# A change to a kernel

A Trainium2 kernel in raw Bass. Each change is traced through the code before it is run; then its result is given, and at the end why.

## The inputs

From the reference program:

~~~python
D_MODEL = 1024
BATCH = 1
SEQ = 256
DEPTH = 2
N_MEM = 256
BLOCK = 128
ROPE_THETA = 10000.0
EPS = 1e-6
NEG = -1e30
MAX_POS_OFFSET = 1024
A_HEADS = 8
A_KV_HEADS = 2
A_GROUP = A_HEADS // A_KV_HEADS
A_HD = 64
A_WINDOW = 128
B_HEADS = 8
B_Q_LORA = 384
B_KV_LORA = 256
B_NOPE = 64
B_ROPE = 32
B_V = 64
C_PATTERNS = ((128, 1), (512, 4), (2048, 16))
N_C_GROUPS = len(C_PATTERNS)
C_HEADS = 8
C_HD = 64
M_HEADS = 4
M_HD = 128
N_BRANCH = 4
BRANCH_W = 512
D_FF = 4 * D_MODEL
IN_SIZES = ((A_HEADS * A_HD, A_KV_HEADS * A_HD, A_KV_HEADS * A_HD, B_Q_LORA, B_KV_LORA, B_ROPE)
            + (C_HEADS * C_HD,) * (3 * N_C_GROUPS)
            + (M_HEADS * M_HD, N_BRANCH * D_MODEL))
N_IN = sum(IN_SIZES)
IN_SPLITS = tuple(int(s) for s in np.cumsum(IN_SIZES)[:-1])
kernel_name = 'hybrid_gated_swa_mla_dilated_mem_block'
_drawn_inputs = setup_inputs
def setup_inputs(seed: int = 0) -> dict:
    key = jax.random.key(seed)
    ks = jax.random.split(key, 32)
    f32 = jnp.float32
    L = DEPTH
    D = D_MODEL
    def nrm(k, shape, scale):
        return jax.random.normal(k, shape, f32) * scale
    def gain(k, shape):
        return 1.0 + 0.1 * jax.random.normal(k, shape, f32)
    x = nrm(ks[0], (BATCH, SEQ, D), 1.0)
    mem = nrm(ks[1], (BATCH, N_MEM, D), 1.0)
    offsets = jax.random.randint(ks[2], (BATCH, 1), 0, MAX_POS_OFFSET, dtype=jnp.int32)
    positions = (offsets + jnp.arange(SEQ, dtype=jnp.int32)[None, :]).astype(jnp.int32)
    return {
        'x': x,
        'mem': mem,
        'positions': positions,
        'g_mix': gain(ks[3], (L, D)),
        'w_in': nrm(ks[4], (L, D, N_IN), D ** -0.5),
        'b_gate': nrm(ks[5], (L, N_BRANCH * D), 0.1),
        'a_qn': gain(ks[6], (L, A_HD)),
        'a_kn': gain(ks[7], (L, A_HD)),
        'a_sink': nrm(ks[8], (L, A_HEADS), 0.5),
        'b_qa_norm': gain(ks[9], (L, B_Q_LORA)),
        'b_kva_norm': gain(ks[10], (L, B_KV_LORA)),
        'b_w_uq': nrm(ks[11], (L, B_Q_LORA, B_HEADS * (B_NOPE + B_ROPE)), B_Q_LORA ** -0.5),
        'b_w_ukv': nrm(ks[12], (L, B_KV_LORA, B_HEADS * (B_NOPE + B_V)), B_KV_LORA ** -0.5),
        'b_qn': gain(ks[13], (L, B_NOPE + B_ROPE)),
        'b_kn': gain(ks[14], (L, B_NOPE + B_ROPE)),
        'c_qn': gain(ks[15], (L, N_C_GROUPS, C_HD)),
        'c_kn': gain(ks[16], (L, N_C_GROUPS, C_HD)),
        'm_g_mem': gain(ks[17], (L, D)),
        'm_w_kv': nrm(ks[18], (L, D, 2 * M_HEADS * M_HD), D ** -0.5),
        'm_qn': gain(ks[19], (L, M_HD)),
        'm_kn': gain(ks[20], (L, M_HD)),
        'w_branch': nrm(ks[21], (L, N_BRANCH, BRANCH_W, D), BRANCH_W ** -0.5),
        'w_out': nrm(ks[22], (L, D, D), D ** -0.5),
        'g_mlp': gain(ks[23], (L, D)),
        'w_up': nrm(ks[24], (L, D, D_FF), D ** -0.5),
        'w_down': nrm(ks[25], (L, D_FF, D), D_FF ** -0.5),
    }
def setup_inputs(seed=0):
    import zlib
    import numpy as np
    out = dict(_drawn_inputs(seed))
    spreads = {}
    factors = {'b_gate': 4.575,
     'a_qn': 4.505,
     'a_kn': 4.406,
     'a_sink': 45.464,
     'b_qa_norm': 4.429,
     'b_qn': 4.456,
     'b_kn': 4.724,
     'c_qn': 4.92,
     'c_kn': 4.946,
     'm_g_mem': 5.206,
     'm_qn': 7.822,
     'm_kn': 8.0}
    for name, (base, spread) in spreads.items():
        noise = np.random.default_rng([zlib.crc32(name.encode()), seed]).standard_normal(out[name].shape)
        drawn = base * np.exp(spread * noise) if base else spread * noise
        out[name] = jnp.asarray(drawn.astype(out[name].dtype))
    for name, factor in factors.items():
        out[name] = (out[name] * factor).astype(out[name].dtype)
    return out
~~~

## The kernel

This version passes the check below. Parts that the changes do not touch are left out, as marked.

~~~python
from contextlib import ExitStack
import numpy as np
import concourse.bass as bass
from concourse import mybir
P = 128
F32 = mybir.dt.float32
F32R = mybir.dt.float32r
BF16 = mybir.dt.bfloat16
I32 = mybir.dt.int32
ALU = mybir.AluOpType
ACT = mybir.ActivationFunctionType
AX_X = mybir.AxisListType.X
D, S, DEPTH = 1024, 256, 2
TT = S // P
DC = D // P
HD, HR = 64, 32
A_H, A_KV = 8, 2
B_H, B_Q, B_C, B_R = 8, 384, 256, 32
B_W = HD + B_R
C_G, C_H = 3, 8
M_H, M_D = 4, 128
BW, FF = 512, 4 * D
DILATION = (1, 4, 16)
EPS, NEG, THETA = 1e-6, -1e30, 10000.0
COL = {"aq": 0, "akv": 512, "cq": 768, "ckv": 1152, "c": 1440, "mq": 1440 + 9 * 512, "gate": 1440 + 10 * 512}
N_IN = COL["gate"] + 4 * D
assert S == 2 * P and DILATION[0] == 1 and all(d % TT == 0 and d * P >= S for d in DILATION[1:])
C_BLOCKS = TT + C_G - 1
C_FROM = (0, P // 2, 0, P // 2)
assert len(C_FROM) == C_BLOCKS and S == 2 * P
UC, NW = 2, 512
RAW, RING = 4, 4
BANKS = 4
HEADS = "AMBC"
STATS, STAT_W, TOPS = 4, TT * A_H, 64
P_RING, PT_RING = {"C": 4, "": 4}, {"A": 4, "M": 2, "B": 8, "C": 2}
UPS, UW = FF // NW, 2 * P
GCOL = {"g_mix": 0, "g_mlp": DC, "m_g_mem": 2 * DC, "b_qa_norm": 3 * DC, "b_kva_norm": 3 * DC + 3,
        "m_qn": 3 * DC + 5, "m_kn": 3 * DC + 6, "b_qn": 3 * DC + 7, "b_kn": 3 * DC + 8}
G_COLS = 3 * DC + 9
GROW = {"aq": 0, "ak": HD, "bq": 8 * HD, "kr": 8 * HD + B_R}
GROW.update({"cq%d" % g: (2 + g) * HD for g in range(C_G)})
GROW.update({"ck%d" % g: (2 + C_G + g) * HD for g in range(C_G)})
GROW_W = 8 * HD + 2 * B_R
SCALE = {"A": HD ** -0.5, "B": B_W ** -0.5, "C": HD ** -0.5, "M": M_D ** -0.5}
MASK = {("A", 0): (0, P), ("A", 1): (P, S), ("B", 0): (0, P), ("B", 1): (P + S, S),
        ("C", 0): (P + 2 * S, C_BLOCKS * P), ("C", 1): (P + 2 * S + C_BLOCKS * P, C_BLOCKS * P)}
MASK_W = P + 2 * S + 2 * C_BLOCKS * P
STAT = {"h": ("h", 0), "y": ("r", 0), "lat": ("r", 0), "lat3": ("r", 3), "m": ("r", 0), "r0": ("r", 0), "r1": ("r", 4)}
LOADS = 7
ALL_LOADS = 9 * DEPTH - 1
FREQ = HD // 2 + B_R // 2
class Item:
    def __init__(self, kind, engine, cost, order, needs, a, since=0.0):
        self.since = since
        self.kind, self.engine, self.cost, self.order, self.needs, self.a = kind, engine, cost, order, needs, a
        self.opens, self.closed_by = 0, []
        self.banks, self.uses = [], []
        self.end, self.tail, self.led = None, None, False
    def glue(self, after):
        self.tail, after.led = after, True
        self.needs += [n for n in after.needs if n[0] is not self and n not in self.needs]
LOOK = {"PE": 0.1, "ACT": 0.25, "DVE": 0.25, "POOL": 0.0, "DMA": 0.0}
def arrange(items):
# ... lines 65 to 69 left out
    for it in items:
        missing[it] = len(it.needs)
        for before, _ in it.needs:
# ... lines 73 to 77 left out
    def open_banks(n):
        ready = sorted((0.0 if bank_closer[b] is None else bank_closer[b].end + hop, b) for b in range(BANKS)
                       if bank_closer[b] is None or bank_closer[b].end is not None)
        return ready[:n] if len(ready) >= n else None
    while left:
# ... lines 83 to 100 left out
        (begin, _), ready, it = best
        waiting[it.engine].remove((ready, it))
        end = begin
        for it in (it, it.tail) if it.tail else (it,):
# ... lines 105 to 114 left out
            for after in followers.get(it, ()):
                missing[after] -= 1
                if not missing[after] and not after.led:
# ... lines 118 to 120 left out
                    at = max(at, after.since)
                    waiting[after.engine].append((at, after))
    return placed
def act_cost(n, pointers=0):
    return 0.19 + n / 1200 + 0.09 * pointers
def dve_cost(n):
    return 0.155 + n / 960
def plan():
    items, last_of = [], {}
    units, jobs, steps = [], [], []
    n = {"chunk": 0, "norm": 0, "tok": 0, "step": 0, "tile": 0, "group": 0, "mix": 0, "gate": 0, "table": 0,
         "v": 0, "ready": 0, "pv": 0, "osplit": 0, "rotated": 0, "move": 0, "up": 0, "msplit": 0,
         "ring": 0, "scale": 0}
    axis = [0.0]
    def item(kind, engine, cost, needs, order=None, chain=None, since=0.0, **a):
        it = Item(kind, engine, cost, axis[0] if order is None else order,
                  [b if isinstance(b, tuple) else (b, None) for b in needs if b is not None], a, since)
        chain = kind if chain is None else chain
        if chain:
            if chain in last_of:
                it.needs.append((last_of[chain], None))
            last_of[chain] = it
        items.append(it)
        return it
    def count(what):
        n[what] += 1
        return n[what] - 1
    stat_turn, stat_last, tok_turns, tok_ready_at, tok_ready_of = {}, {}, {}, {}, {}
    plain_turns, plain_last = {}, {}
    unit_chunks = []
    held = {"sq": [], "x": [], "xjobs": (), "early": [], "heads": []}
    class Job:
        pass
    def new_job(w, cn):
        job = Job()
        job.j, job.w, job.cn, job.last, job.taken = len(jobs), w, cn, None, None
        jobs.append(job)
        return job
    def unit(w, row, kn, col, cn, l, stat, chunk, first, last, job=None, up=None, sides=((0, 1),)):
        u = len(units)
        units.append(dict(w=w, l=l, row=row, kn=kn, col=col, cn=cn))
        ahead = axis[0] - 9.0
        load = item("load", "DMA", kn * cn * 512 / 300e3,
                    [unit_chunks[u - RAW]["lo"] if u >= RAW else None], order=ahead, u=u)
        hi = item("hi", "ACT", act_cost(kn * cn), [(load, 1.2 if u < RAW else 2.0), unit_chunks[u - RING]["chunks"][-1] if u >= RING else None],
                  order=ahead, u=u)
        lo = item("lo", "DVE", dve_cost(kn * cn), [hi], order=ahead, u=u)
        own = []
        name, c0 = STAT[stat]
        for i, tts in [(i, tts) for tts in sides for i in range(kn)]:
            c = c0 + chunk + i
            begins, ends = first and i == 0, last and i == kn - 1
            needs = [lo, stat_last[name, c][0]]
            if begins and job is not None and job.j >= 2:
                needs.append(jobs[job.j - 2].taken)
            passes = 3 * len(tts) * (cn / 2400 + 0.0135) if up is None else 3 * cn // P * (S / 2400 + 0.0135)
            it = item("chunk", "PE", passes, needs, u=u, i=i, tts=tts, cn=cn, n=count("chunk"), job=job, up=up,
                      first=begins, last=ends, name=name, c=c, turn=stat_last[name, c][1])
            if begins and up is not None:
                up.opener = it
                it.opens = UW // P
            stat_last[name, c][2].append(it)
            own.append(it)
            axis[0] += it.cost
        unit_chunks.append(dict(load=load, lo=lo, chunks=own))
        (job or up).last = own[-1]
    def again(count_, job):
        for own in unit_chunks[-count_:]:
            for it in list(own["chunks"]):
                a = dict(it.a, n=count("chunk"), tts=(1,))
                other = item("chunk", "PE", it.cost, [own["lo"]], **a)
                stat_last[a["name"], a["c"]][2].append(other)
                own["chunks"].append(other)
                job.last = other
    def pieces(w, rows, col, cn, l, stat, row0=0, chunk0=0, part=None, job=None, fine=False):
        kc = rows // P
        job = new_job(w, cn) if job is None else job
        singles = 2 * UC if fine else 0
        room = UC * NW // cn
        for k in list(range(singles)) + list(range(singles, kc, room)):
            if part is None or part[0] <= k < part[1]:
                kn = 1 if k < singles else min(room, kc - k)
                unit(w, row0 + k * P, kn, col, cn, l, stat, chunk0 + k, k == 0, k + kn == kc, job=job)
        return job
    def norm(job, segs, factor, home=None, **k):
        q, tok = count("norm"), count("tok")
        if home is None:
# ... lines 208 to 216 left out
        job.taken = take
# ... lines 218 to 220 left out
        cost = sum(dve_cost(g["n"] * g["d"] * TT) + 0.25 for g in segs)
# ... lines 222 to 233 left out
        norms.append(dict(pow=pw, use=sc))
# ... lines 235 to 296 left out
    def turns(tok, count_, width, dest, mode="plain", gain=None, l=0, order=None):
        plain_turns[dest] = []
        for c in range(0, count_, 2):
            done, job = tok_ready_of[tok]
            turn(("tok", tok), [done], c, min(2, count_ - c), width, dest, mode, gain, l, order=order, home=homes[tok],
                 ready=tok_ready_at.get(tok), scaled=scaled_at.get(tok))
    def row_norm(source, l, factor, came, tt, **k):
        q = count("norm")
        sqr = item("square", "ACT", act_cost(D) + 0.2, list(came) + held["sq"] + [norms[q - STATS]["pow"] if q >= STATS else None],
                   since=15.0, order=axis[0] + 40.0 if factor == "mlp" else 8.0 if not l and source == "x" else None,
                   q=q, src=source, tt=tt, l=l, **k)
        sm = item("sums", "DVE", 0.5, [sqr], q=q, src=source, tt=tt, factor=factor)
        held["sq"] = [sm]
        pw = item("pow", "POOL", 0.56, [sm], q=q, w=1, src=source, tt=tt, factor=factor)
        norms.append(dict(pow=pw, use=sm))
        eps_at[factor] = sm
        factor_at[factor] = pw
    factor_at = {}
    def copy_values(job, dest, factor, takes, stage=None, after=None):
        v = count("v")
        it = item("copyv", "ACT", 1.3 if factor else 0.6, [job.last, factor_at.get(factor), after], order=axis[0] - 0.0, job=job, dest=dest, factor=factor, v=v, after=after,
                  takes=takes, root=factor_at.get(factor))
        values_at[dest] = it
        if takes:
            job.taken = it
        if stage:
            values_at[dest] = moved[stage] = item("vmove", "ACT", 1.5, [(it, 0.3)], job=job, dest=dest, stage=stage, k=count("move"))
        return it
# ... lines 325 to 353 left out
        each, side = sts[0]["blocks"], 2 if branch in "ABC" else 1
        cost = 0.108 * len(sts) * each + 0.35 if branch in "AC" else 0.216 * len(sts) * each + 0.05
# ... lines 356 to 372 left out
        for st, own in zip(sts, masks_of):
# ... lines 374 to 391 left out
        first, i = sts[0], sts[0]["i"]
        blocks = sum(P - q0 for q0 in C_FROM) / P if branch == "C" else first["blocks"]
        cost = 0.109 * len(sts) * blocks + 0.25 if branch != "M" else 0.218 * blocks
# ... lines 395 to 406 left out
    def split_outs(l, branch, dest, order):
        name, c0 = STAT[dest]
        came = [outs_at[l, branch, tt] for tt in range(TT)]
        readers = [r for c in range(BW // P) for r in stat_last.get((name, c0 + c), (None, None, []))[2]]
        k = count("osplit")
        hi = item("osplit_hi", "ACT", act_cost(BW * TT), came + readers, order=order, branch=branch, c0=c0, name=name, k=k,
                  groups=[on.a["group"]["opener"] for on in came], readers=max((r.a["n"] + 1 for r in readers), default=0))
        lo = item("osplit_lo", "DVE", dve_cost(BW * TT), [hi], order=order, branch=branch, c0=c0, name=name, k=k)
        split_at[branch] = lo
        for c in range(BW // P):
            stat_last[name, c0 + c] = (lo, lo, [])
    def split_mem(c, m, l, came, order):
        name, c0 = STAT["m"]
        readers = [r for i in range(m) for r in stat_last.get((name, c0 + c + i), (None, None, []))[2]]
        k = count("msplit")
        about = dict(c=c, m=m, l=l, k=k, half=c * TT // DC, gain="m_g_mem")
        hi = item("mem_hi", "ACT", m * act_cost(S, 1), [came] + readers, order=order, readers=max((r.a["n"] + 1 for r in readers), default=0),
                  **about)
        lo = item("mem_lo", "DVE", m * dve_cost(S), [hi], order=order, **about)
        for i in range(m):
            stat_last[name, c0 + c + i] = (lo, lo, [])
# ... lines 428 to 431 left out
    def heads_of(l, branch, heads):
        if branch == "A":
            together = [(h, A_H // A_KV + (h ^ 1), h + 1, A_H // A_KV + h) for h in range(0, A_H // A_KV, 2)]
        elif branch in "BC":
            together = [(h, h + 1) for h in range(0, heads, 2)]
        else:
            together = [(h,) for h in range(heads)]
        return [(l, branch, hs, tt, heads) for tt in range(TT) for hs in together]
    def spread(todo, start, end):
        here = axis[0]
        for i, a in enumerate(todo):
            axis[0] = start + (end - start) * i / len(todo)
            head_steps(*a)
        axis[0] = here
# ... lines 446 to 461 left out
    for l in range(DEPTH):
        def x_turns(c0, c1, dest, gain, came, jobs_needed, order=None):
            for c, m in [(c, 1) for c in range(c0, half)] * (not jobs_needed) + [(c, 2) for c in range(max(c0, 0 if jobs_needed else half), c1, 2)]:
                turn(("x", jobs_needed), came if jobs_needed else [(x_loads[min(c // 2, 2)], 1.2)], c, m, P, dest, "split", gain, l,
                     order=order if jobs_needed or c >= half else c - 20.0)
# ... lines 467 to 469 left out
        for tt in range(TT):
            row_norm("x", l, "mix", held["x"], tt, jobs=held["xjobs"])
        for tt in range(TT):
# ... lines 473 to 477 left out
        def w_in(col, cn, part=None, job=None, fine=False):
            return pieces("w_in", D, col, cn, l, "h", part=part, job=job, fine=fine)
# ... lines 480 to 577 left out
        for part in ((0, half), (half, DC)):
# ... lines 579 to 584 left out
        for cg in range(2):
# ... lines 586 to 597 left out
        for tt in range(TT):
            row_norm("x", l, "mlp", came, tt, jobs=tuple(half_jobs))
        axis[0] -= 4.0
        down = [new_job("w_down", BW) for _ in range(2)]
        def down_units(f, cg):
            if l + 1 == DEPTH and f == UPS - 1 and cg:
                for k in range(0, NW // P, UC):
                    unit("w_down", f * NW + k * P, UC, cg * BW, BW, l, "r%d" % (f % 2), k, False, k + UC == NW // P, job=down[cg],
                         sides=((0,),))
                down[cg].sides = [down[cg].last]
                again(2, down[cg])
                return
            for k in range(0, NW // P, UC):
                unit("w_down", f * NW + k * P, UC, cg * BW, BW, l, "r%d" % (f % 2), k, f == 0 and k == 0,
                     f == UPS - 1 and k + UC == NW // P, job=down[cg])
        for f in range(UPS):
            name, c0 = STAT["r%d" % (f % 2)]
            for part in range(NW // UW):
                up = Job()
                for k in range(0, DC, 2 * UC):
                    unit("w_up", k * P, 2 * UC, f * NW + part * UW, UW, l, "h", k, k == 0, k + 2 * UC == DC, up=up)
                cs = range(c0 + part * UW // P, c0 + (part + 1) * UW // P)
                k = count("up")
                about = dict(k=k, up=up, place=2 * (f % 2) + part, cs=cs, name=name)
                rl = item("up_relu", "ACT", UW // P * act_cost(S), [up.last] + ups_hi[k - 4:k - 3] if k >= 4 else [up.last], **about)
# ... lines 623 to 630 left out
                    stat_last[name, c] = (lo, lo, [])
            if f:
                for cg in range(2):
                    down_units(f - 1, cg)
        held["x"], held["xjobs"] = [], ()
        came, half_jobs, root = [], [], factor_at["mlp"]
        for cg in range(2):
            down_units(UPS - 1, cg)
            if l + 1 == DEPTH and cg:
                item("residual", "DVE", 0.7, [down[cg].sides[0], root], job=down[cg], cg=cg, tts=(0, 1), after=down[cg].sides[0], root=root)
                item("residual", "DVE", 0.7, [down[cg].last, root], job=down[cg], cg=cg, tts=(1, 2), after=down[cg].last, root=root)
                continue
            rs = item("residual", "DVE", 1.4, [down[cg].last, root], job=down[cg], cg=cg, order=axis[0] - 3.0, tts=(0, 2), after=down[cg].last,
                      root=root)
            down[cg].taken = rs
            came.append(rs)
            half_jobs.append(down[cg])
            if l + 1 < DEPTH:
                for c in range(cg * half, (cg + 1) * half, 2):
                    turn(("x", tuple(half_jobs)), list(came), c, 2, P, "h", "split", "g_mix", l + 1)
        held["x"], held["xjobs"] = came, tuple(half_jobs)
    placed = arrange(items)
    for k, it in enumerate(e for e in placed["ACT"] if e.kind == "evict" and e.a["mode"] == "split"):
        it.a["hi"] = k
    return units, jobs, placed, n, unit_chunks, homes
def hybrid_block(nc, x, mem, positions, inv_freq, g_mix, w_in, b_gate, a_qn, a_kn, a_sink, b_qa_norm, b_kva_norm,
                 b_w_uq, b_w_ukv, b_qn, b_kn, c_qn, c_kn, m_g_mem, m_w_kv, m_qn, m_kn, w_branch, w_out, g_mlp,
                 w_up, w_down, out):
    units, jobs, placed, count, unit_chunks, homes = plan()
# ... lines 660 to 665 left out
    for it in placed["PE"]:
# ... lines 667 to 672 left out
        if it.kind in ("turn", "scores", "pturn", "gains_turn"):
# ... lines 674 to 680 left out
    for it in placed["ACT"]:
# ... lines 682 to 684 left out
    for it in placed["DVE"]:
# ... lines 686 to 688 left out
    with ExitStack() as ctx:
        def sb(name, shape, dt=F32):
            return ctx.enter_context(nc.sbuf_tensor(name, shape, dt))
        def sem(name):
            return ctx.enter_context(nc.semaphore(name))
        xs = sb("xs", [P, TT, D])
# ... lines 695 to 716 left out
        sums, root = sb("sums", [P, STATS, STAT_W]), sb("root", [P, STATS, STAT_W])
# ... lines 718 to 721 left out
        factor = {n: sb("factor_" + n, [P, TT]) for n in ("mix", "mlp", "mem")}
        den = sb("den", [P, TOPS])
        at = [0]
        def part(n):
            at[0] += n
            return early[:, (at[0] - n) * S:at[0] * S]
# ... lines 728 to 739 left out
        mem_home = nc.dram_tensor("mem_home", [P, DC, S], F32, kind="Internal").ap()
# ... lines 741 to 754 left out
        def home_of(home):
            place = tok[:, home] if home in (0, 1) else (q_c if home[0] == "q" else k_c)[:, int(home[2])].rearrange("p c s -> p (c s)")
            return place.rearrange("p (t c) -> p t c", t=TT)
        lent = PT_RING["B"] - PT_RING["M"]
# ... lines 759 to 767 left out
        sides = {"qC%d" % g: q_c[:, g].rearrange("p c (t i) -> p c t i", t=TT) for g in range(C_G)}
        sides.update({"kC%d" % g: k_c[:, g].rearrange("p c (t i) -> p c t i", t=TT) for g in range(1, C_G)})
        outs = {"A": o_t[:, 0], "B": o_t[:, 1], "M": o_t[:, 2], "C": o_c}
        ps_d = ctx.enter_context(nc.psum_tensor("ps_d", [P, 2, TT, NW], F32))
        ps_b = ctx.enter_context(nc.psum_tensor("ps_b", [P, BANKS, NW], F32))
# ... lines 773 to 775 left out
        set_free = [sem("set_free%d" % i) for i in range(2)]
# ... lines 777 to 780 left out
        means_ready, root_ready = sem("means_ready"), sem("root_ready")
# ... lines 782 to 793 left out
        mem_rounded = sem("mem_rounded")
        gains_landed = sem("gains_landed")
        x_landed, freq_landed = [sem("x_landed%d" % i) for i in range(3)], sem("freq_landed")
        seeded = sem("seeded")
        pool_const, dve_const, ident_ready = sem("pool_const"), sem("dve_const"), sem("ident_ready")
        angle_ready, trig_ready, table_ready = sem("angle_ready"), sem("trig_ready"), sem("table_ready")
        g_first_landed, g_first_turned, g_first_kept = sem("g_first_landed"), sem("g_first_turned"), sem("g_first_kept")
        g_rows_landed = sem("g_rows_landed")
        dve_chain, pool_chain = sem("dve_chain"), sem("pool_chain")
        stored, half_added, part_added = sem("stored"), sem("half_added"), sem("part_added")
        block = ctx.enter_context(nc.Block())
        def set_value(job):
            return job.j // 2 + 1
        def turned(eng, t):
            eng.wait_ge(bank_full[t.banks[0]], t.a["full"][0])
        def emptied(eng, t):
            eng.wait_ge(bank_free[t.banks[0]], t.a["freed"][0])
        def left_by(eng, it):
            if it.kind == "vmove":
                eng.wait_ge(v_moved[it.a["k"] % 2], 16 * 2 * TT * (it.a["k"] // 2 + 1))
            else:
                eng.wait_ge(pv_done, it.a["k"] + 1)
        def up_place(places, a):
            return places.rearrange("p t d -> p (t d)")[:, a["place"] * NW:(a["place"] + 1) * NW].rearrange("p (c s) -> p c s", s=S)
        def unit_in(places, u):
            w = units[u]
            return places[:, u % RING, 0:w["kn"] * w["cn"]].rearrange("p (k n) -> p k n", n=w["cn"])
        def gain_of(a, c, wd=P):
            return g_all[0:wd, a["l"], GCOL[a["gain"]] + c:GCOL[a["gain"]] + c + 1]
        def den_of(st):
            return den[:, st["top"]:st["top"] + 1]
        def top_of(st):
            return neg_top[:, st["top"]:st["top"] + 1]
        def prob_of(st):
            return (prob_c if st["branch"] == "C" else prob)[:, st["slot"]]
        def by_halves(place, g):
            return place.rearrange("p (t g i) -> p g t i", t=TT, g=C_G - 1)[:, g - 1]
        def turned_prob_of(st):
            return turned_probs[st["branch"]][st["pt_slot"]]
        def row_gains(l):
            return [(g_row[:, GROW[n]:GROW[n] + g.shape[-1]], g) for n, g in
                    (("aq", a_qn[l:l + 1, :]), ("ak", a_kn[l:l + 1, :]),
                     ("cq0", c_qn.rearrange("l g d -> l (g d)")[l:l + 1, :]),
                     ("ck0", c_kn.rearrange("l g d -> l (g d)")[l:l + 1, :]),
                     ("bq", b_qn[l:l + 1, HD:B_W]), ("kr", b_kn[l:l + 1, HD:B_W]))] + [(sink[:], a_sink[l:l + 1, :])]
        x_rows = x.rearrange("b (t p) d -> p (b t) d", p=P)
        @block.sync
        def _(sp):
            at_u = {}
            for u, w in enumerate(units):
                if u >= RAW:
                    sp.wait_ge(lo_split, u - RAW + 1)
                l, r0 = w["l"], w["l"] * rows[w["w"]] + w["row"]
                src = flat[w["w"]][r0:r0 + w["kn"] * P, w["col"]:w["col"] + w["cn"]]
                sp.dma_start(unit_in(raw, u), src.rearrange("(k p) n -> p k n", p=P))\
                    .then_inc(raw_landed[u % RAW], 16)
                if u == 5:
                    sp.dma_start(xs[:, :, NW:D], x_rows[:, :, NW:D]).then_inc(x_landed[2], 16)
                if u == 4:
                    sp.dma_start(pos_in.bitcast(I32), positions.rearrange("b (t p) -> p (b t)", p=P),
                                 allow_slow_non_contiguous=True).then_inc(freq_landed, 16)
                    sp.dma_start(inv_in, inv_freq.broadcast_to([P, FREQ])).then_inc(freq_landed, 16)
                if l == 0 and u >= 9 or l and units[u - 1]["l"] < l:
                    at_u[l] = min(at_u.get(l, u), u)
                if l in at_u:
                    if l and u == at_u[l]:
                        sp.wait_ge(gain_table, count["table"] // DEPTH * l)
                    for dst, src in row_gains(l)[2 * (u - at_u[l]):2 * (u - at_u[l]) + 2]:
                        sp.dma_start(dst, src.broadcast_to([P, src.shape[1]]), allow_slow_non_contiguous=True).then_inc(gains_landed, 16)
            to = out.rearrange("b (t p) d -> p (b t) d", p=P)
            first, second = jobs[-2], jobs[-1]
            sp.wait_ge(set_free[first.j % 2], set_value(first))
            sp.dma_start(to[:, :, 0:NW], xs[:, :, 0:NW]).then_inc(stored, 16)
            sp.wait_ge(half_added, 1)
            sp.dma_start(to[:, 0, NW:D], xs[:, 0, NW:D]).then_inc(stored, 16)
            sp.wait_ge(set_free[second.j % 2], set_value(second))
            sp.dma_start(to[:, 1, NW:D], xs[:, 1, NW:D]).then_inc(stored, 16)
            sp.wait_ge(stored, 48)
        @block.gpsimd
        def _(pool):
            nc.gpsimd.memset(no_mask[:], 0.0).then_inc(seeded, 1)
            nc.gpsimd.memset(ident[:], 0.0).then_inc(pool_chain, 1)
            nc.gpsimd.memset(power[:], -0.5)
            nc.gpsimd.memset(inverse[:], -1.0)
            nc.gpsimd.memset(g_rows, 1.0).then_inc(pool_chain, 1)
            pool.wait_ge(pool_chain, 2)
            nc.gpsimd.affine_select(out=ident[:], in_=ident[:], compare_op=ALU.not_equal, fill=1.0, base=0,
# ... lines 881 to 892 left out
            for it in placed["POOL"]:
                a = it.a
                if it.kind == "pow":
# ... lines 896 to 898 left out
                    by = inverse[:] if a["factor"] == "mlp" else power[:, 0:w]
                    nc.gpsimd.tensor_tensor(to, sums[:, slot, 0:w], by, ALU.pow).then_inc(root_ready, 1)
                elif it.kind == "table":
                    i, rw, rope = a["i"], a["rw"], a["rope"]
# ... lines 903 to 939 left out
        def _(act):
            act.dma_start(xs[:, :, 0:2 * P], x_rows[:, :, 0:2 * P]).then_inc(x_landed[0], 16)
            act.dma_start(g_first, g_mix[0].rearrange("(c p) -> c p", p=P)).then_inc(g_first_landed, 16)
            act.dma_start(xs[:, :, 2 * P:NW], x_rows[:, :, 2 * P:NW]).then_inc(x_landed[1], 16)
            act.wait_ge(seeded, 1)
            nc.scalar.activation(nothing[:], no_mask[:], ACT.Sin)
            gained = False
            for it in placed["ACT"]:
                a = it.a
                if it.kind == "keep_first":
                    act.wait_ge(g_first_turned, 1)
                    nc.scalar.activation(g_all[:, 0, 0:DC], ps_d[:, 1, 1, 0:DC], ACT.Copy).then_inc(g_first_kept, 1)
                elif it.kind == "gains_kept":
                    t = a["of"]
# ... lines 954 to 957 left out
                elif it.kind == "hi":
                    u = a["u"]
                    act.wait_ge(raw_landed[u % RAW], 16 * (u // RAW + 1))
                    if u >= RING:
                        act.wait_ge(unit_done, unit_chunks[u - RING]["chunks"][-1].a["n"] + 1)
                    nc.scalar.activation(unit_in(w_hi, u), unit_in(raw, u), ACT.Copy).then_inc(hi_split, 1)
                elif it.kind == "sines":
# ... lines 965 to 998 left out
                    job, seg, tile = a["job"], a["segs"][0], home_of(homes[a["tok"]])
# ... lines 1000 to 1139 left out
        def _(dve):
            chain = [0]
            def link(ins):
                chain[0] += 1
                ins.then_inc(dve_chain, 1)
                dve.wait_ge(dve_chain, chain[0])
            def rotated(a):
                seg, rope = a["segs"][-1], a["rope"]
                rw = B_R if rope in ("bq", "kr") else HD
                n, st = seg["n"], seg.get("st", seg["d"])
                if rope == "kr":
                    region = kr[:].unsqueeze(2)
                else:
                    tile = home_of(homes[a["tok"]])
                    region = tile[:, :, 0:n * st].rearrange("p t (h d) -> p t h d", d=st)[:, :, :, st - rw:st]
                return region, rot[:, 0:TT * n * rw].rearrange("p (t h d) -> p t h d", t=TT, d=rw), rw
            gained = False
            for it in placed["DVE"]:
# ... lines 1158 to 1251 left out
                        nc.vector.tensor_scalar(eps_f[a["factor"]][:, a["tt"]:a["tt"] + 1], v, EPS, None, ALU.mult)\
# ... lines 1253 to 1355 left out
                elif it.kind == "oevict":
# ... lines 1357 to 1359 left out
                    if a["branch"] == "C":
                        to = outs["C"].rearrange("p c (q t) -> p c t q", t=TT)
                    nc.vector.tensor_copy(to[:, :, a["tt"]], ps_b[:, b].rearrange("p (c q) -> p c q", q=P)).then_inc(bank_free[b], 1)
                elif it.kind == "osplit_lo":
                    dve.wait_ge(o_hi_split, a["k"] + 1)
                    hi, lo = (y[:, a["c0"]:a["c0"] + BW // P] for y in stat[a["name"]])
                    nc.vector.tensor_tensor(lo, outs[a["branch"]], hi.bitcast(F32), ALU.subtract).then_inc(o_split, 1)
                elif it.kind == "gate":
                    i, job = a["i"], a["job"]
                    dve.wait_ge(unit_done, job.last.a["n"] + 1)
                    dve.wait_ge(bias_landed[i % 2], 16 * (i // 2 + 1))
                    dve.wait_ge(root_ready, a["root"].a["q"] + 1)
                    dve.wait_ge(pv_done, a["pv"].a["k"] + 1)
                    for tt in range(TT):
                        last = nc.vector.scalar_tensor_tensor(out=gated[:, i % 2, tt], in0=ps_d[:, job.j % 2, tt],
                                                              scalar=factor["mix"][:, tt:tt + 1], in1=bias[:, i % 2],
                                                              op0=ALU.mult, op1=ALU.add)
                    last.then_inc(set_free[job.j % 2], 1)
                elif it.kind == "mix":
                    i, job, cg = a["i"], a["job"], a["cg"]
# ... lines 1380 to 1385 left out
                    nc.vector.scalar_tensor_tensor(out=dst, in0=gated[:, i % 2], scalar=1.0, in1=ps_d[:, job.j % 2],
                                                   op0=ALU.add, op1=ALU.mult).then_inc(set_free[job.j % 2], 1)
                    if not a["first"]:
                        dve.wait_ge(set_free[job.j % 2], set_value(job))
                        nc.vector.tensor_tensor(y, y, dst, ALU.add).then_inc(y_added, 1)
                elif it.kind == "up_lo":
                    dve.wait_ge(up_rounded, a["k"] + 1)
                    hi, lo = (y[:, a["cs"][0]:a["cs"][-1] + 1] for y in stat[a["name"]])
                    nc.vector.tensor_tensor(lo, up_place(squared, a), hi.bitcast(F32), ALU.subtract).then_inc(up_split, 1)
                elif it.kind == "residual":
                    job, cg, (t0, t1) = a["job"], a["cg"], a["tts"]
                    dve.wait_ge(unit_done, a["after"].a["n"] + 1)
                    if a["root"] is not None:
                        dve.wait_ge(root_ready, a["root"].a["q"] + 1)
                        for tt in range(t0, t1):
                            xc = xs[:, tt, cg * NW:(cg + 1) * NW]
                            last = nc.vector.scalar_tensor_tensor(out=xc, in0=ps_d[:, job.j % 2, tt], scalar=factor["mlp"][:, tt:tt + 1],
                                                                  in1=xc, op0=ALU.mult, op1=ALU.add)
                        last.then_inc(half_added if t1 == 1 else set_free[job.j % 2], 1)
                        continue
                    c0, c1 = a["cols"]
                    xc = xs[:, t0:t1, cg * NW + c0:cg * NW + c1]
                    nc.vector.tensor_tensor(xc, ps_d[:, job.j % 2, t0:t1, c0:c1], xc, ALU.add)\
                        .then_inc(set_free[job.j % 2] if c1 == NW else part_added, 1)
                else:
                    assert False, it.kind
        @block.tensor
        def _(pe):
            def idle_turns(n):
                for _ in range(n):
                    nc.tensor.transpose(ps_d[:, 1, 0, 0:P], ident[:], ident[:])
            pe.wait_ge(ident_ready, 1)
            idle_turns(14)
            for it in placed["PE"]:
# ... lines 1420 to 1422 left out
                for b, closes, count_freed in a["prior"]:
                    if closes is not None and closes.kind == "mask":
                        pe.wait_ge(masked, closes.a["e"] + 1)
                    elif closes is not None:
                        pe.wait_ge(bank_free[b], count_freed)
                if it.kind == "gains_first":
                    pe.wait_ge(g_first_landed, 16)
                    nc.tensor.transpose(ps_d[:, 1, 1, 0:DC], g_first, ident[0:DC, 0:DC]).then_inc(g_first_turned, 1)
                elif it.kind == "gains_turn":
                    b, n_rows = it.banks[0], DEPTH * G_COLS
                    pe.wait_ge(g_rows_landed, 16 * ALL_LOADS)
                    nc.tensor.transpose(ps_b[:, b, 0:n_rows], g_rows, ident[0:n_rows, 0:n_rows]).then_inc(bank_full[b], 1)
                elif it.kind == "chunk":
                    job, up = a["job"], a["up"]
                    if a["first"] and job is not None and job.j >= 2:
                        pe.wait_ge(set_free[job.j % 2], set_value(job) - 1)
                    if a["turn"].kind == "osplit_lo":
                        pe.wait_ge(o_split, a["turn"].a["k"] + 1)
                    elif a["turn"].kind == "mem_lo":
                        pe.wait_ge(mem_split, a["turn"].a["k"] + 1)
                    elif a["turn"].kind == "up_lo":
                        pe.wait_ge(up_split, a["turn"].a["k"] + 1)
                    else:
                        emptied(pe, a["turn"])
                    if a["i"] == 0 or 1 not in a["tts"]:
                        pe.wait_ge(lo_split, a["u"] + 1)
                    hi, lo = stat[a["name"]]
                    if up is not None:
                        for c, b in enumerate(up.opener.banks):
                            wh, wl = (unit_in(w, a["u"])[:, a["i"], c * P:(c + 1) * P] for w in (w_hi, w_lo))
                            o = ps_b[:, b, 0:S]
                            nc.tensor.matmul(o, wh, hi[:, a["c"]], start=a["first"], stop=False)
                            nc.tensor.matmul(o, wh, lo[:, a["c"]], start=False, stop=False)
                            last = nc.tensor.matmul(o, wl, hi[:, a["c"]], start=False, stop=a["last"])
                        last.then_inc(unit_done, 1)
                        continue
                    wh, wl = (unit_in(w, a["u"])[:, a["i"]] for w in (w_hi, w_lo))
                    for tt in a["tts"]:
                        o = ps_d[:, job.j % 2, tt, 0:a["cn"]]
                        cut = slice(tt * P, (tt + 1) * P)
                        nc.tensor.matmul(o, hi[:, a["c"], cut], wh, start=a["first"], stop=False)
                        nc.tensor.matmul(o, hi[:, a["c"], cut], wl, start=False, stop=False)
                        last = nc.tensor.matmul(o, lo[:, a["c"], cut], wh, start=False, stop=a["last"])
                    last.then_inc(unit_done, 1)
                elif it.kind == "turn":
                    (src, i), b, m, wd = a["source"], it.banks[0], a["m"], a["width"]
                    if src == "tok":
                        if a["ready"] is not None:
                            pe.wait_ge(tok_ready, a["ready"] + 1)
                        else:
                            pe.wait_ge(scaled, a["scaled"] + 1)
                    elif src == "x":
                        if not i:
                            pe.wait_ge(x_landed[min(a["c"] // 2, 2)], 16)
                        for job in i:
                            pe.wait_ge(set_free[job.j % 2], set_value(job))
                        if a["piece"]:
                            pe.wait_ge(part_added, a["piece"])
                    elif src == "mem":
                        for tt in range(TT):
                            pe.wait_ge(mem_landed[tt], 16 * (a["l"] + 1))
                    elif src == "Y":
                        pe.wait_ge(y_added, a["mixed"].a["added"])
                    for k in range(m * TT):
                        c, tt = a["c"] + k // TT, k % TT
# ... lines 1488 to 1524 left out
                elif it.kind == "pturn":
                    st, b = a["st"], it.banks[0]
                    pe.wait_ge(prob_scaled, st["s"] + 1)
                    for k in range(a["m"]):
                        last = nc.tensor.transpose(ps_b[:, b, k * P:(k + 1) * P], prob_of(st)[:, k * P:(k + 1) * P], ident[:])
                    last.then_inc(bank_full[b], 1)
                elif it.kind == "pv":
# ... lines 1532 to 1536 left out
                    for v in a["values"]:
                        if a["first"]:
                            if v.kind == "vmove":
                                left_by(pe, v)
                            elif v.a["takes"]:
                                pe.wait_ge(set_free[v.a["job"].j % 2], set_value(v.a["job"]))
                            else:
                                pe.wait_ge(v_ready, v.a["shared"])
                    d = M_D if branch == "M" else HD
                    if branch == "C":
# ... lines 1547 to 1560 left out
_INS = ["x", "mem", "positions", "inv_freq", "g_mix", "w_in", "b_gate", "a_qn", "a_kn", "a_sink", "b_qa_norm",
        "b_kva_norm", "b_w_uq", "b_w_ukv", "b_qn", "b_kn", "c_qn", "c_kn", "m_g_mem", "m_w_kv", "m_qn", "m_kn",
        "w_branch", "w_out", "g_mlp", "w_up", "w_down"]
def kernel(**inputs):
# ... lines 1565 to 1570 left out
    for name in _INS:
        a = np.ascontiguousarray(inputs[name])
        arrays[f"in_{name}_dram"] = a
        args.append(nc.dram_tensor(f"in_{name}_dram", a.shape, mybir.dt.from_np(a.dtype), kind="ExternalInput").ap())
    out = nc.dram_tensor("out_0_dram", (1, S, D), F32, kind="ExternalOutput").ap()
# ... lines 1576 to 1579 left out
~~~

## The check

Each version is built for the chip and then run in the instruction-level simulator with its race detector on. The run must end, and the outputs must be finite and agree with the reference within bounds. A version can fail by a data race, a semaphore race, a deadlock, NaN or inf, wrong values, a read of memory that it has not written, or a refusal by the build. The simulator fills memory that was never written with NaN and refuses most reads of bytes that still belong to an earlier tile. The race detector takes semaphore waits and drains, with what follows from them, as order. Queue order serves between TensorE's matmuls and transposes, except in the row-tile case below; on another engine it does not order a compute instruction's write after an earlier compute instruction's read, whatever the distance. It also counts as data races, when nothing orders them, two engines on one PSUM bank and 32-partition quadrant, reads included; two matmuls from different row tiles of one tiling mode into one bank and quadrant; and two Pool instructions in which different Q7 cores both read or both write the same 16 partitions, the cores being counted from each operand's start partition. A wait on an engine's compute instruction covers its earlier compute instructions. Most reads of SBUF or PSUM bytes last written under another tensor's name are refused, padding included.

## Change 1, to the kernel above

~~~diff
--- before.py
+++ after.py
@@ -29,6 +29,7 @@
 C_FROM = (0, P // 2, 0, P // 2)
 assert len(C_FROM) == C_BLOCKS and S == 2 * P
 UC, NW = 2, 512
+LAST_COLS = ((0, 3 * P), (3 * P, NW))
 RAW, RING = 4, 4
 BANKS = 4
 HEADS = "AMBC"
@@ -184,14 +185,15 @@
             axis[0] += it.cost
         unit_chunks.append(dict(load=load, lo=lo, chunks=own))
         (job or up).last = own[-1]
-    def again(count_, job):
-        for own in unit_chunks[-count_:]:
-            for it in list(own["chunks"]):
-                a = dict(it.a, n=count("chunk"), tts=(1,))
-                other = item("chunk", "PE", it.cost, [own["lo"]], **a)
+    def again(count_, job, lent):
+        mine = [(own, it) for own in unit_chunks[-count_:] for it in own["chunks"]]
+        for part, cols in enumerate(LAST_COLS):
+            for own, it in mine:
+                a = dict(it.a, n=count("chunk"), tts=(1,), part=part, cols=cols, lent=lent, first=it is mine[0][1], last=it is mine[-1][1])
+                other = item("chunk", "PE", 3 * ((cols[1] - cols[0]) / 2400 + 0.0135), [own["lo"], lent.taken], **a)
                 stat_last[a["name"], a["c"]][2].append(other)
                 own["chunks"].append(other)
-                job.last = other
+            job.sides.append(other)
     def pieces(w, rows, col, cn, l, stat, row0=0, chunk0=0, part=None, job=None, fine=False):
         kc = rows // P
         job = new_job(w, cn) if job is None else job
@@ -605,11 +607,14 @@
                     unit("w_down", f * NW + k * P, UC, cg * BW, BW, l, "r%d" % (f % 2), k, False, k + UC == NW // P, job=down[cg],
                          sides=((0,),))
                 down[cg].sides = [down[cg].last]
-                again(2, down[cg])
+                again(2, down[cg], down[0])
                 return
             for k in range(0, NW // P, UC):
                 unit("w_down", f * NW + k * P, UC, cg * BW, BW, l, "r%d" % (f % 2), k, f == 0 and k == 0,
                      f == UPS - 1 and k + UC == NW // P, job=down[cg])
+            if l + 1 == DEPTH and f == UPS - 2 and cg:
+                down[cg].main = down[cg].last
+                down[cg].main.a["stops"] = (1,)
         for f in range(UPS):
             name, c0 = STAT["r%d" % (f % 2)]
             for part in range(NW // UW):
@@ -637,11 +642,15 @@
         for cg in range(2):
             down_units(UPS - 1, cg)
             if l + 1 == DEPTH and cg:
-                item("residual", "DVE", 0.7, [down[cg].sides[0], root], job=down[cg], cg=cg, tts=(0, 1), after=down[cg].sides[0], root=root)
-                item("residual", "DVE", 0.7, [down[cg].last, root], job=down[cg], cg=cg, tts=(1, 2), after=down[cg].last, root=root)
+                about = dict(job=down[cg], cg=cg, root=root)
+                item("residual", "DVE", 0.7, [down[cg].main, root], tts=(1, 2), after=down[cg].main, cols=(0, NW), signal=None, **about)
+                item("residual", "DVE", 0.7, [down[cg].sides[0], root], tts=(0, 1), after=down[cg].sides[0], cols=(0, NW), signal="part", **about)
+                for part, (side, cols) in enumerate(zip(down[cg].sides[1:], LAST_COLS)):
+                    item("residual", "DVE", dve_cost(cols[1] - cols[0]), [side, root], tts=(1, 2), after=side, cols=cols, lent=down[0], part=part,
+                         signal="set" if part else "part", **about)
                 continue
             rs = item("residual", "DVE", 1.4, [down[cg].last, root], job=down[cg], cg=cg, order=axis[0] - 3.0, tts=(0, 2), after=down[cg].last,
-                      root=root)
+                      root=root, cols=(0, NW), signal="set")
             down[cg].taken = rs
             came.append(rs)
             half_jobs.append(down[cg])
@@ -800,7 +809,7 @@
         g_first_landed, g_first_turned, g_first_kept = sem("g_first_landed"), sem("g_first_turned"), sem("g_first_kept")
         g_rows_landed = sem("g_rows_landed")
         dve_chain, pool_chain = sem("dve_chain"), sem("pool_chain")
-        stored, half_added, part_added = sem("stored"), sem("half_added"), sem("part_added")
+        stored, part_final, part_added = sem("stored"), sem("part_final"), sem("part_added")
         block = ctx.enter_context(nc.Block())
         def set_value(job):
             return job.j // 2 + 1
@@ -864,11 +873,14 @@
             first, second = jobs[-2], jobs[-1]
             sp.wait_ge(set_free[first.j % 2], set_value(first))
             sp.dma_start(to[:, :, 0:NW], xs[:, :, 0:NW]).then_inc(stored, 16)
-            sp.wait_ge(half_added, 1)
+            sp.wait_ge(part_final, 1)
             sp.dma_start(to[:, 0, NW:D], xs[:, 0, NW:D]).then_inc(stored, 16)
+            end = NW + LAST_COLS[1][0]
+            sp.wait_ge(part_final, 2)
+            sp.dma_start(to[:, 1, NW:end], xs[:, 1, NW:end]).then_inc(stored, 16)
             sp.wait_ge(set_free[second.j % 2], set_value(second))
-            sp.dma_start(to[:, 1, NW:D], xs[:, 1, NW:D]).then_inc(stored, 16)
-            sp.wait_ge(stored, 48)
+            sp.dma_start(to[:, 1, end:D], xs[:, 1, end:D]).then_inc(stored, 16)
+            sp.wait_ge(stored, 64)
         @block.gpsimd
         def _(pool):
             nc.gpsimd.memset(no_mask[:], 0.0).then_inc(seeded, 1)
@@ -1395,15 +1407,19 @@
                 elif it.kind == "residual":
                     job, cg, (t0, t1) = a["job"], a["cg"], a["tts"]
                     dve.wait_ge(unit_done, a["after"].a["n"] + 1)
+                    c0, c1 = a["cols"]
                     if a["root"] is not None:
                         dve.wait_ge(root_ready, a["root"].a["q"] + 1)
                         for tt in range(t0, t1):
-                            xc = xs[:, tt, cg * NW:(cg + 1) * NW]
-                            last = nc.vector.scalar_tensor_tensor(out=xc, in0=ps_d[:, job.j % 2, tt], scalar=factor["mlp"][:, tt:tt + 1],
+                            xc = xs[:, tt, cg * NW + c0:cg * NW + c1]
+                            src = ps_d[:, a["lent"].j % 2, a["part"], 0:c1 - c0] if "lent" in a else ps_d[:, job.j % 2, tt, c0:c1]
+                            last = nc.vector.scalar_tensor_tensor(out=xc, in0=src, scalar=factor["mlp"][:, tt:tt + 1],
                                                                   in1=xc, op0=ALU.mult, op1=ALU.add)
-                        last.then_inc(half_added if t1 == 1 else set_free[job.j % 2], 1)
+                        if a["signal"] == "set":
+                            last.then_inc(set_free[job.j % 2], 1)
+                        elif a["signal"] == "part":
+                            last.then_inc(part_final, 1)
                         continue
-                    c0, c1 = a["cols"]
                     xc = xs[:, t0:t1, cg * NW + c0:cg * NW + c1]
                     nc.vector.tensor_tensor(xc, ps_d[:, job.j % 2, t0:t1, c0:c1], xc, ALU.add)\
                         .then_inc(set_free[job.j % 2] if c1 == NW else part_added, 1)
@@ -1434,7 +1450,10 @@
                     nc.tensor.transpose(ps_b[:, b, 0:n_rows], g_rows, ident[0:n_rows, 0:n_rows]).then_inc(bank_full[b], 1)
                 elif it.kind == "chunk":
                     job, up = a["job"], a["up"]
-                    if a["first"] and job is not None and job.j >= 2:
+                    if "lent" in a:
+                        if a["first"]:
+                            pe.wait_ge(set_free[a["lent"].j % 2], set_value(a["lent"]))
+                    elif a["first"] and job is not None and job.j >= 2:
                         pe.wait_ge(set_free[job.j % 2], set_value(job) - 1)
                     if a["turn"].kind == "osplit_lo":
                         pe.wait_ge(o_split, a["turn"].a["k"] + 1)
@@ -1457,12 +1476,15 @@
                         last.then_inc(unit_done, 1)
                         continue
                     wh, wl = (unit_in(w, a["u"])[:, a["i"]] for w in (w_hi, w_lo))
+                    c0, c1 = a["cols"] if "lent" in a else (0, a["cn"])
+                    wh, wl = wh[:, c0:c1], wl[:, c0:c1]
                     for tt in a["tts"]:
-                        o = ps_d[:, job.j % 2, tt, 0:a["cn"]]
+                        o = ps_d[:, a["lent"].j % 2, a["part"], 0:c1 - c0] if "lent" in a else ps_d[:, job.j % 2, tt, 0:a["cn"]]
                         cut = slice(tt * P, (tt + 1) * P)
+                        stop = a["last"] or tt in a.get("stops", ())
                         nc.tensor.matmul(o, hi[:, a["c"], cut], wh, start=a["first"], stop=False)
                         nc.tensor.matmul(o, hi[:, a["c"], cut], wl, start=False, stop=False)
-                        last = nc.tensor.matmul(o, lo[:, a["c"], cut], wh, start=False, stop=a["last"])
+                        last = nc.tensor.matmul(o, lo[:, a["c"], cut], wh, start=False, stop=stop)
                     last.then_inc(unit_done, 1)
                 elif it.kind == "turn":
                     (src, i), b, m, wd = a["source"], it.banks[0], a["m"], a["width"]
~~~

### Trace

1. The hunks in order.
- `LAST_COLS = ((0, 3 * P), (3 * P, NW))`: column ranges (0,384) and (384,512).
- `again`: replays the last two units' chunks for tt=1, once per column range. It carries `part`, `cols`, `lent`, and its own `first`/`last`, and appends one end chunk per range to `job.sides`.
- `down_units`: passes `down[0]` as `lent`. The last chunk of f=6, cg=1 becomes `main`, with `stops=(1,)`.
- Residual items, last layer, cg=1: four of them. `main` (tt=1, all columns, signal None), side 0 (tt=0, "part"), part 0 (tt=1, columns 0:384, "part"), part 1 (tt=1, 384:512, "set"). The ordinary one gains `cols` and `signal`.
- `half_added` becomes `part_final`.
- SP stores: four, waiting on `part_final` 1 and 2, then `set_free`; final `stored` is 64.
- DVE residual: reads `ps_d` of the lent set for the parts, and increments according to `signal`.
- PE chunk: lent chunks wait on the lent set, slice the weights, write lent banks, and use `stop`.

2. Plan-time names. `UPS` = 4096/512 = 8, so the loop over f issues `down_units` for 0..6, and f=7 follows. `main` is set at f=6, cg=1, before the f=7 residuals. `down[cg].taken = rs` runs for cg=0 before `down_units(7, 1)`, so `lent.taken` exists. `mine` holds 2 units × 2 chunks = 4 entries and is built before the appends, so eight replayed chunks come out. `sides` ends with three entries; `zip(sides[1:], LAST_COLS)` yields two. Every name is defined.

3. Accumulation. In set 1 of `down[1]` (the set `job.j % 2`), tt=1 receives f=0..6 and closes by `stop = a["last"] or tt in a.get("stops", ())`. Bank tt=0 continues through the f=7 units with `sides=((0,),)`. The f=7 share for tt=1 lands in the lent set: part 0 in bank `[.., 0, 0:384]`, part 1 in bank `[.., 1, 0:128]`. Each part has `first` on its first of four chunks and `last` on its fourth. Different banks mean one start does not clear the other's bits, per the Trainium skill's PSUM page. The sum main + part is algebraically the full product, each scaled by the same `factor["mlp"]`. Values agree.

4. Does PE overwrite the lent banks while DVE still reads them? The first lent chunk of each part waits `set_free[lent.j % 2] >= set_value(lent)`, and `rs` for cg=0 carries `signal="set"`, which raises it after both tt. Ordered. Reads of part 0 (bank 0) while PE writes part 1 (bank 1) use different banks; likewise `main` reading bank tt=1 while PE fills tt=0.

5. Semaphore totals. `part_final` reaches 1 with side 0 and 2 with part 0, both on DVE in the "residual" chain order. `set_free` of `down[1]` rises once, with part 1. SP issues four stores, 4 × 16 = 64. No count is short, and no wait is circular: PE waits on `rs`, which needs only f=7, cg=0.

6. Stores against later DVE writes. Store two covers tt=0; store three covers tt=1, columns 512:896; store four covers 896:1024 after part 1. Part 1 writes only the last 128 columns, so no store in flight overlaps it.

7. New feature: tt=1 of `xs[:, 1, 512:1024]` is now updated twice on DVE. `main` reads and writes all 512 columns (`in1=xc`, `out=xc`). Part 0 then reads and writes 512:896, part 1 reads and writes 896:1024. What orders part 0 after `main`? The waits in front of part 0 are `unit_done` (PE) and `root_ready` (Pool, an old `pow`). `main` has `signal=None`, so it increments nothing. No `link(...)` is called.

8. Indirect order: could PE's `unit_done` carry a DVE increment issued after `main`? Side 0's `part_final` covers `main`, but only SP waits on it. The lent chunks wait on `set_free` of `down[0]`, raised by `rs`. The items share the chain "residual": `it.needs.append((last_of[chain], None))`, so `main` stands after `rs` on DVE. A wait on `rs` therefore covers only what precedes it, not `main`. Their `up_split` wait concerns f=7's `up_lo`, which f=7, cg=0 already needed, hence before `rs`.

9. Remaining carrier: `lo_split`. Call the last unit U. The order is U-5, U-4 = f=6 cg=1; U-3, U-2 = f=7 cg=0; U-1, U = f=7 cg=1. `hi` of U needs the last chunk of U-4, which is `main`'s chunk; `lo` of U needs that `hi`. Costs: hi 0.19 + 1024/1200 ≈ 1.04 µs, lo ≈ 1.22 µs. `rs` needs four chunks of f=7 cg=0 beyond `main`, each 6 × (512/2400 + 0.0135) ≈ 1.36 µs, about 5.4 µs. So `lo` of U becomes ready well before `rs`, and thus before `main` on DVE. `arrange` is partly left out, but by these costs `lo` of U precedes `main`. If it did, `lo_split` does not cover `main` either.

10. Does queue order suffice? The Trainium skill's VectorE page says the DRAIN does not make a same-engine read-after-write safe, and that one intervening DVE op removed the measured staleness. Side 0's residual stands between. Yet the check states that on an engine other than TensorE queue order does not order a write after an earlier read, whatever the distance: `main` reads `xs[:, 1, 512:896]` and part 0 writes those bytes. The kernel's own habit agrees: in "mix" the dependent `tensor_tensor` follows `dve.wait_ge(set_free[...], set_value(job))`. The removed code touched each of these bytes only once per layer in this stage, so it needed no such wait.

11. Operands: `scalar_tensor_tensor` takes one PSUM tensor and one SBUF tensor, at fp32; legal. Weight slices of 384 and 128 columns stay within one bank. The lent chunk outputs start at column 0. Nothing here is refused.

12. Weighing. Arithmetic, counts, bank use and shapes hold. The unsynchronised pair `main` → part 0 (and part 1) on `xs` is met once near the end, with no semaphore path visible. Only a `lo` split placed between them would order it, and the costs speak against that. A data race is expected as the first failure.

Verdict before the run: it fails with a data race (chance of passing: 12 in 100).

### Result

The version failed with a data race.

~~~text
RaceCondition: Single-core race (core 0)
READ(xs) without proper synchronization with prior op WRITE(xs) which is DVE instruction #1308, but this READ is only synchronized with DVE instructions through #1307.
Prior Instruction I-6341 : DVE TensorScalarPtr wait:S[root_ready]>=42 out=[dt.float32@xs_set+1536:[[2048, 128], [1, 512]]] in=[dt.float32@ps_d_set+1536:[[2048, 128], [1, 512]], dt.float32@factor_mlp_set+1:[[2, 128], [1, 1]], dt.float32@xs_set+1536:[[2048, 128], [1, 512]]] op0=AluOpType.mult reverse0=False op1=AluOpType.add reverse1=False apply_transpose=False is_tensor_scalar_addr=False is_scalar_tensor_tensor=True is_tensor_tensor_scan=False negate_second_output=False 
Current Instruction I-6347 : DVE TensorScalarPtr wait:S[root_ready]>=42 out=[dt.float32@xs_set+1536:[[2048, 128], [1, 384]]] in=[dt.float32@ps_d_set:[[2048, 128], [1, 384]], dt.float32@factor_mlp_set+1:[[2, 128], [1, 1]], dt.float32@xs_set+1536:[[2048, 128], [1, 384]]] op0=AluOpType.mult reverse0=False op1=AluOpType.add reverse1=False apply_transpose=False is_tensor_scalar_addr=False is_scalar_tensor_tensor=True is_tensor_tensor_scan=False negate_second_output=False  update:S[part_final]++1
~~~

## Trying a fix

Steps 7 and 10 found this fault. Write #1308 (I-6341) is `main`, without an update; read I-6347 is part 0, synchronized only through #1307. With `signal=None`, `main` has no increment, and nothing on VectorE waits for it before part 0. `link(last)` there supplies increment and wait, and covers part 1's 128 columns as well.

~~~diff
--- before.py
+++ after.py
@@ -1420,4 +1420,6 @@
                         elif a["signal"] == "part":
                             last.then_inc(part_final, 1)
+                        else:
+                            link(last)
                         continue
                     xc = xs[:, t0:t1, cg * NW + c0:cg * NW + c1]
~~~

Only `main` reaches the new branch. It raises `dve_chain`, and the Vector engine waits for that count before side 0 and both parts, so neither part overtakes its read or write of `xs`. The wait depends on an instruction already issued, so it cannot close a cycle, and `part_final` still ends at 2. A hidden second fault among the lent banks or the left-out users of `dve_chain` is the remaining risk, a small one. Chance of passing: 90 in 100.

The patched version passed the check.

The simulator's pass confirms that the order after `main` suffices; no chip ran the patched version. The fault is cured with more order than needed: `link(last)` also holds side 0, which writes tt=0 and touches none of `main`'s bytes. The column split, the lent banks and the four stores all stay. No printed line shows another place to mend.

## Why change 1 failed

The check takes waits and drains as order. VectorE's queue order did not serve for part 0's read after `main`'s write, and by the check's text it does not serve for a write after an earlier read either. Before the change, each byte had one update at this stage, so no wait between updates was needed.

On a chip harm is unlikely (not run): the Trainium skill's VectorE page measured one intervening DVE op removing this staleness, and side 0's residual stands between by the residual chain.

The trace in hindsight. The forecast was right, by the true cause. Steps 7 and 8 decided it: `main` "increments nothing", and a wait on `rs` "covers only what precedes it, not `main`".

Step 10 rests its forecast on the write after an earlier read; the message reports the read after the write on the same pair. Step 9 rested on costs because `arrange` is partly left out; the result settles its doubt, since no `lo` split covered `main`.

To carry over. When a change splits one accumulation into several read-modify-writes of the same SBUF bytes on VectorE, check that a drain stands between them, or that each earlier update, or a compute instruction behind it on that engine, increments a semaphore which the next one waits on, directly or through another engine; an update with neither, as `main` here, leaves the next unordered for the checker. The same holds for any other pair on VectorE in which bytes are read after a write or written after a read.
